# A change to a kernel

A Trainium2 kernel in raw Bass. Each change is traced through the code before it is run; then its result is given, and at the end why.

## The inputs

From the reference program:

~~~python
D_MODEL = 2048
BATCH = 1
SEQ = 256
DEPTH = 1
ATTN_WIDTH = D_MODEL // 2
ATTN_HEAD_DIM = 128
N_ATTN_HEADS = ATTN_WIDTH // ATTN_HEAD_DIM
SSM_WIDTH = D_MODEL - ATTN_WIDTH
SSM_HEAD_DIM = 64
N_SSM_HEADS = SSM_WIDTH // SSM_HEAD_DIM
N_SSM_GROUPS = 2
SSM_HEADS_PER_GROUP = N_SSM_HEADS // N_SSM_GROUPS
D_STATE = 128
SSM_CONV = 4
SSM_CHUNK = 256
SSM_CONV_CH = SSM_WIDTH + 2 * N_SSM_GROUPS * D_STATE
MOBA_BLOCK = 256
MOBA_TOPK = 3
MOBA_Q_CHUNK = 32
REL_BUCKETS = 32
REL_MAX_DIST = 128
FFN_DIM = 5632
FFN_CONV = 3
IN_COLS = 3 * ATTN_WIDTH + 2 * SSM_WIDTH + 2 * N_SSM_GROUPS * D_STATE + N_SSM_HEADS
EPS = 1e-6
GRID_W = 64
MEM_LEN = 256
NA_HEADS = 8
NA_HEAD_DIM = 128
NA_WIDTH = NA_HEADS * NA_HEAD_DIM
NA_ROWS_MAX = 8
NA_COLS = 16
MLA_HEADS = 8
MLA_Q_RANK = 512
MLA_KV_RANK = 256
MLA_NOPE_DIM = 128
MLA_ROPE_DIM = 64
MLA_V_DIM = 128
MLA_QK_DIM = MLA_NOPE_DIM + MLA_ROPE_DIM
MLA_WIDTH = MLA_HEADS * MLA_V_DIM
ROPE_THETA = 10000.0
Q_BLOCK = 128
X_HEADS = 4
def setup_inputs(seed=0):
    out = dict(first_inputs(seed))
    for name, value in second_inputs(seed + 1).items():
        if name != "x":
            out[name + "_2"] = value
    return out
def setup_inputs(seed=0):
    import zlib
    import numpy as np
    out = dict(_drawn_inputs(seed))
    spreads = {}
    factors = {'norm_mix_g': 2.761,
     'conv_ssm_b': 8.0,
     'd_skip': 4.111,
     'ssm_norm_g': 3.47,
     'norm_ffn_g': 3.278,
     'conv_ffn_b': 8.0,
     'ln_mix_2': 2.926,
     'q_norm_2': 8.0,
     'kv_norm_2': 4.916,
     'na_out_norm_2': 5.122,
     'mla_out_norm_2': 5.479,
     'ln_mem_2': 8.0,
     'mem_norm_2': 8.0,
     'ln_ffn_2': 5.037,
     'final_norm_2': 2.789}
    for name, (base, spread) in spreads.items():
        noise = np.random.default_rng([zlib.crc32(name.encode()), seed]).standard_normal(out[name].shape)
        drawn = base * np.exp(spread * noise) if base else spread * noise
        out[name] = __import__('jax').numpy.asarray(drawn.astype(out[name].dtype))
    for name, factor in factors.items():
        out[name] = (out[name] * factor).astype(out[name].dtype)
    return out
~~~

## The kernel

This version passes the check below. Parts that the changes do not touch are left out, as marked.

~~~python
from contextlib import ExitStack
import numpy as np
import concourse.bass as bass
from concourse import mybir
F32 = mybir.dt.float32
F32R = mybir.dt.float32r
I32 = mybir.dt.int32
ALU = mybir.AluOpType
ACT = mybir.ActivationFunctionType
AX_X = mybir.AxisListType.X
P = 128
D = 2048
S = 256
# ... lines 14 to 26 left out
GRID = 64
STREAM = [("xk", 16), ("xv", 16), ("xs", 8), ("dt", 1), ("bz", 12), ("qkv", 24), ("wb", 8), ("wa", 8), ("up", 88), ("down", 44),
# ... lines 29 to 35 left out
H0 = {k: 2 * v for k, v in T0.items()}
GROUPS = [("msum", 1), ("xk", 4), ("xv", 4), ("xs", 2), ("dt", 1), ("bz", 3), ("qkv", 6), ("wb", 4), ("wa", 4), ("up", 22), ("down", 2),
          ("win2", 8), ("uq", 3), ("rot", 1), ("ukv", 4), ("wa2", 4),
          ("wb2", 4), ("xq", 4), ("xo", 4), ("gu", 22), ("down2", 2)]
G0, _g = {}, 0
for _name, _n in GROUPS:
    G0[_name] = _g
# ... lines 43 to 46 left out
ADA_AT, ADA_TURN, ADA_LAST, ADA_SEM = [], [], [], []
_count, _user, _n = [0] * 5, [None] * 5, 0
for _end, _places in ADA_RINGS:
# ... lines 50 to 52 left out
        ADA_AT.append(_places[_i])
        ADA_TURN.append(_count[_i])
        ADA_LAST.append(_user[_i])
        ADA_SEM.append(_i)
        _user[_i] = _n + _k
# ... lines 58 to 67 stand in the diff
    _v += _n
NVEC = _v
CONST = [("tri", 256), ("after", 128), ("ident", 128), ("cos", 256), ("sin", 256), ("rot", 128), ("fold", 32)]
C0, _c = {}, 0
for _name, _n in CONST:
# ... lines 73 to 79 stand in the diff
    AL0[_name], TMP0[_name] = _a, _t
    _a += _n
    _t += _n * _ring
def al_before(name):
    return AL0[name]
def moba_at(u):
    return AL0["moba"] + u if u < 2 else AL0["moba2"] + u - 2
def tmp_before(name):
    return TMP0[name]
K0 = {"mem": 0, "mix": 4, "ffn": 8, "lnmix": 12, "qkv": 20}
NORM = {_n: _i + 1 for _i, _n in enumerate(["mem", "mix", "mixs", "moba", "ffn", "lnmix", "qkv", "na", "mla"])}
# ... lines 91 to 113 left out
def block_program(nc, stream, ada, xT, memT, vecs, consts, onehot, relb, rpb_dram, fin_row, out, rel_small,
                  rel_dram, k_dram, v_dram):
    ctx = ExitStack()
    with ctx:
        def sb(name, shape, dt=F32):
            return ctx.enter_context(nc.sbuf_tensor(name, shape, dt))
        def sem(name):
            return ctx.enter_context(nc.semaphore(name))
# ... lines 122 to 126 left out
        a_hi, a_lo = a_both[:, :, 0, :], a_both[:, :, 1, :]
# ... lines 128 to 135 left out
        vec = sb("vec", [P, NVEC])
# ... lines 137 to 143 left out
        def region(r, chunks=8, at=0):
            a = r * 2048 + at * S
            return arena[:, a:a + chunks * S].rearrange("p (c t) -> p c t", t=S)
# ... lines 147 to 156 left out
        tab_hot, tab_rel = arena[0:32, 6144:6656], arena[0:32, 6656:6664]
# ... lines 158 to 166 left out
        ps = ctx.enter_context(nc.psum_tensor("ps", [P, 8, 512], F32))
        tab_row = stage_v[0:8, 0:REL]
        dt_row = stage_v[0:16, REL:REL + S]
        def xtok(t, lo, n):
            half, at = lo // 512, lo % 512
            return stage_v[:, lo:lo + n] if t == 0 else v_r[:, half, 512 + at:512 + at + n]
        scratch = arena[:, 14336:15360]
        row_a, row_b, row_c = rstd[:, 0:S], rstd[:, S:2 * S], rstd[:, 2 * S:3 * S]
        def part(k):
            return stage_v[:, k * S:(k + 1) * S]
        def part2(k):
# ... lines 178 to 183 stand in the diff
            return small[:, 40 + 4 * i + t:41 + 4 * i + t]
        tok_v, tok_u = small[:, 16:18], small[:, 18:20]
        TOKENS = {"na": small[:, 20:22], "mla": small[:, 22:24], "lnmem": small[:, 24:26], "lnffn": small[:, 40:42]}
        def token(name, t):
            return TOKENS[name][:, t:t + 1]
# ... lines 189 to 192 left out
        def staging(k):
            at = k % 2 * 1024
            s = arena[:, 12288 + at:13312 + at] if k < 4 else work[:, at:at + 1024]
# ... lines 196 to 200 left out
        def tmp_of(k):
            return tmp[:, k % 2, :].rearrange("p (c t) -> p c t", t=S)
        def head_gain(h):
            return col("na_g", h) if h < 8 else col("mla_g", h - 8)
# ... lines 205 to 210 left out
        def operand_at(name, n):
            return 8 if name == "down" and n == 2 else n % 2 * 4
        def ada_part(p):
            return ps[:, 4 + 2 * p:6 + 2 * p, :].rearrange("p b n -> p (b n)")
# ... lines 215 to 220 stand in the diff
        ada_landed = [sem(f"ada_landed{i}") for i in range(5)]
        hi_ready, lo_ready = sem("hi_ready"), sem("lo_ready")
        half_used = sem("half_used")
        evac = [sem("evac0"), sem("evac1")]
        evac_b = sem("evac_b")
        ones_ready = sem("ones_ready")
# ... lines 227 to 229 left out
        tmp_ready, ah_ready, al_ready = sem("tmp_ready"), sem("ah_ready"), sem("al_ready")
        hid_ready, hs_ready, hl_ready = sem("hid_ready"), sem("hs_ready"), sem("hl_ready")
        silu_ready, tap_ready = sem("silu_ready"), sem("tap_ready")
        scr_stored, rel_landed = sem("scr_stored"), sem("rel_landed")
        rel_ps, rel_row = sem("rel_ps"), sem("rel_row")
# ... lines 235 to 241 left out
        c_ready = sem("c_ready")
# ... lines 243 to 264 left out
        def col(name, i=0, n=1):
            return vec[:, V0[name] + i:V0[name] + i + n]
        def const(name, a=0, b=None):
            width = dict(CONST)[name]
            return con[:, C0[name] + a:C0[name] + (width if b is None else b)]
        def acc(G):
            return ps[:, 2 * (G % 2):2 * (G % 2) + 2, :].rearrange("p b (c t) -> p (b c) t", t=S)
# ... lines 272 to 281 left out
        def ada_slot(n):
            at = ADA_AT[n] - 15360
            return arena[:, ADA_AT[n]:ADA_AT[n] + 1024] if at < 0 else work[:, 3072 + at:4096 + at]
        def head_out(u, chunks):
            if chunks == 1:
                return ps[:, 6 + u % 2:7 + u % 2, 0:S]
            return acc(u)[:, 0:chunks, :]
# ... lines 289 to 298 left out
        def _(sp):
            def stream_tile(t, first=False, i=None, step=4):
                if not first:
                    sp.wait_ge(lo_ready, 2 * t - 2 * RAW + 2 if i is None else i * 2 * step + (2 * t - 2 * RAW + 2))
                sp.dma_start(raw[:, t % RAW], stream[t if i is None else i * step + t])\
                  .then_inc(raw_landed[t % RAW], 16)
            def ada_row(n):
                if ADA_LAST[n] is not None:
# ... lines 307 to 311 left out
                if ADA_AT[n] == 15360 and n < ADA_Q + 4:
                    sp.wait_ge(al_ready, al_before("mix") + 4)
                if n == ADA_X:
                    sp.wait_ge(r_ready, NORM["mixs"])
# ... lines 316 to 349 left out
            with sp.Fori(0, 8) as g:
                for s in range(8):
                    stream_tile(101 + s, i=g, step=8)
# ... lines 353 to 384 left out
        def _(pool):
            pool.memset(ones[:, :], 1.0).then_inc(ones_ready, 1)
            def low_part(h, i=None):
                pool.wait_ge(hi_ready, h + 1 if i is None else i * 8 + (h + 1))
                pool.tensor_tensor(w_lo[:, h % SLOTS], raw_half(h), w_hi[:, h % SLOTS].bitcast(F32),
                                   ALU.subtract).then_inc(lo_ready, 1)
# ... lines 391 to 396 left out
        def _(act):
            def hi(h, base):
                n = base if h is None else h + base
                tile_slot = (base // 2) % 4
                count = 16 * (base // 8 + 1)
                if h is None and base == 0:
                    act.wait_ge(first_landed, 16)
                else:
                    act.wait_ge(raw_landed[tile_slot], count if h is None else h * 2 + count)
                if h is not None or base >= SLOTS:
# ... lines 407 to 414 left out
            def gained(dst, src, gain, n=4):
                for j in range(n):
                    ins = act.activation(dst[:, j, :], src[:, j, :], ACT.Copy, scale=gain(j))
                return ins
# ... lines 419 to 424 left out
            def operand(name, q, at, free):
                k = tmp_before(name) + q
                act.wait_ge(tmp_ready, k + 1)
                act.wait_ge(half_used, free)
                act.copy(a_hi[:, at:at + 4, :], tmp_of(k)).then_inc(ah_ready, 1)
            def load_bias(u, kind, h):
                slot = bias[:, u % 2, :]
                if kind == "moba":
# ... lines 433 to 437 left out
            def exp_head(u):
                act.wait_ge(max_ready, u + 1)
                src = logit[:, u % 2, :] if u < 16 else ps[:, 4 + u % 2, :]
                for qt in range(2):
                    ins = act.activation(prob[:, u % 2, keys(u, qt)], src[:, keys(u, qt)],
                                         ACT.Exp, bias=small[:, 4 * (u % 2) + qt:4 * (u % 2) + qt + 1],
                                         scale=1.0 if u < 16 else 192 ** -0.5,
                                         accum_out=small[:, 8 + 4 * (u % 2) + qt:9 + 4 * (u % 2) + qt])
                ins.then_inc(exp_done, 1)
                if u < 6:
                    load_bias(u + 2, "moba", u + 2)
                elif 8 <= u < 14:
# ... lines 450 to 452 left out
                n = 512 if u >= 8 else 384
                act.copy(probT[:, u % 2, 0:n], ps[:, 6 + u % 2, 0:n]).then_inc(pt_copied, 1)
            def head_operand(u, queries, at, gain, free):
                act.wait_ge(o_ready, u + 1)
                o = ps[:, 6 + u % 2, 0:S]
# ... lines 458 to 476 stand in the diff
            act.dma_start(con[:, :], consts).then_inc(s_const, 16)
            def spill_out(g):
                G = G0["xk"] + g
                act.wait_ge(evac[G % 2], G // 2 + 1)
                act.dma_start(k_dram[g] if g < 4 else v_dram[g - 4], stage(g)).then_inc(spill[g], 16)
            def mix_operand(q):
                k = tmp_before("mix") + q
                act.wait_ge(xr_ready, q + 1)
                t = tmp_of(k)
                for j in range(4):
                    c = 4 * q + j
                    ins = act.activation(t[:, j, :], t[:, j, :], ACT.Identity, bias=mod[:, 1, c:c + 1],
                                         scale=mod[:, 0, c:c + 1])
                ins.then_inc(tmp_ready, 1)
                operand("mix", q, 4 * q, 58 + 2 * q)
            for h in range(2, 64):
                hi(None, h + 3)
                if h == 3:
                    square2(2, memory[:, 8:12, :])
                if h == 4:
                    square2(3, memory[:, 12:16, :])
# ... lines 498 to 500 left out
                if h in (29, 31, 33, 35):
                    q = (29, 31, 33, 35).index(h)
                    act.wait_ge(s_res[q], 16)
                    square2(K0["mix"] + q, res_quad(q))
                if h in (44, 50, 57):
# ... lines 506 to 511 left out
                    for t in range(2):
                        ins = act.activation(st[:, t, :], acc_tok(G)[:, t, :], ACT.Copy, scale=tok(0, t))
# ... lines 514 to 525 left out
            for t in range(2):
                ins = act.activation(st[:, t, :], acc_tok(G)[:, t, :], ACT.Copy, scale=tok(0, t))
# ... lines 528 to 539 left out
            def first_taps(name, g, j, par):
                act.wait_ge(half_used, H0[name] + 8 * g + 8)
                for c in range(4):
                    act.activation(conv[:, par, c, :], acc(G0[name] + g)[:, c, :], ACT.Identity,
                                   scale=col("cs_w", 4 * (4 * j + c) + 3), bias=col("cs_b", 4 * j + c))\
# ... lines 545 to 567 left out
            act.activation(dts[:, 3, 0:16], col("alog", 0, 16), ACT.Exp).then_inc(dt_exp, 1)
            his(hb + 16, 3)
            for j in range(2):
# ... lines 571 to 574 left out
                act.activation(z_r[:, 4 * j:4 * j + 4, :], acc(G), ACT.Silu).then_inc(evac[G % 2], 1)
# ... lines 576 to 579 left out
            def qkv_out(g):
# ... lines 581 to 587 left out
                if g < 4:
                    act.copy(region(0, 16)[:, 4 * g:4 * g + 4, :], acc(G)).then_inc(evac[G % 2], 1)
# ... lines 590 to 592 left out
            def mixs_high(q):
                act.wait_ge(y_scaled, q + 1)
                act.wait_ge(half_used, hq + 46 + 2 * q)
                act.copy(a_hi[:, 8 + 4 * q:12 + 4 * q, :], z_r[:, 4 * q:4 * q + 4, :]).then_inc(ah_ready, 1)
# ... lines 597 to 611 left out
            def segment_in(h):
# ... lines 613 to 615 left out
                for r, row in ((seg_hi, 4), (seg_lo, 5)):
                    act.activation(r[:, h % 2, 0:S], tri, ACT.Copy, scale=dts[:, row, h:h + 1])
# ... lines 618 to 682 left out
            act.activation(row_b, ps[:, 4, 0:S], ACT.Ln, scale=1.0 / D, bias=small[:, 36:37]).then_inc(log_ready, 1)
            act.wait_ge(log_ready, 1)
            act.activation(row_a, row_b, ACT.Exp, scale=-0.5).then_inc(root_ready, 1)
# ... lines 686 to 692 left out
            def ffn_silu(g, i=None):
                act.wait_ge(taps_ready, g + 1 if i is None else i * 2 + (g + 1))
                act.activation(conv[:, g % 2, 0:2, :], conv[:, g % 2, 0:2, :], ACT.Silu).then_inc(silu_ready, 1)
            def hidden_high(name, n):
# ... lines 697 to 701 left out
                act.copy(a_hi[:, a:a + 4, :], hidden[:, 4 * quad:4 * quad + 4, :]).then_inc(hs_ready, 1)
# ... lines 703 to 728 left out
            def with_gain(name, q, gain):
                if q >= 2:
                    act.wait_ge(al_ready, al_before(name) + q - 1)
                k = tmp_before(name) + q
                gained(tmp_of(k), res[:, 4 * q:4 * q + 4, :], gain).then_inc(tmp_ready, 1)
# ... lines 734 to 737 left out
            def fin_squares(q):
                square2(K0["lnmix"] + 2 * q, res_quad(q))
                act.wait_ge(sq2_ready, K0["lnmix"] + 2 * q + 1)
                gained(res_quad(q), res_quad(q), lambda j: col("fin_g", 4 * q + j)).then_inc(fg_ready, 1)
# ... lines 742 to 765 left out
            gained(ckv_r[:, 0:4, :], ckv_r[:, 0:4, :], lambda j: col("q_g", j)).then_inc(tmp_ready, 1)
# ... lines 767 to 788 left out
            gained(ckv_r[:, 4:6, :], ckv_r[:, 4:6, :], lambda j: col("kv_g", j), 2).then_inc(tmp_ready, 1)
# ... lines 790 to 812 left out
            def side(i):
                if i == 2:
                    act.wait_ge(tmp_ready, t_qkv + 1)
                    act.wait_ge(half_used, hw2 + 58)
                    act.copy(a_hi[:, 8:12, :], ckv_r[:, 0:4, :]).then_inc(ah_ready, 1)
                if i == 3:
                    act.wait_ge(tmp_ready, t_qkv + 2)
                    act.wait_ge(half_used, hw2 + 59)
                    act.copy(a_hi[:, 12:14, :], ckv_r[:, 4:6, :]).then_inc(ah_ready, 1)
                if i in (14, 15):
# ... lines 823 to 827 left out
                    for t in range(2):
                        ins = act.activation(v2_r[:, t, 512 * j:512 * j + 512], acc_tok(G)[:, t, :], ACT.Copy,
                                             scale=tok(1, t))
# ... lines 831 to 850 left out
            act.wait_ge(al_ready, al_before("mla") + 8)
# ... lines 852 to 864 left out
            def turned_high(name, q, free):
                act.wait_ge(quad_turned, (4 if name == "lnffn" else 0) + q + 1)
                act.wait_ge(half_used, free)
                gained(a_hi[:, 4 * q:4 * q + 4, :], quad_turned_at(q), lambda j: col(name + "_g", 4 * q + j)).then_inc(ah_ready, 1)
# ... lines 869 to 888 left out
            def exp_x(u):
                act.wait_ge(max_ready, u + 1)
                for qt in range(2):
                    ins = act.activation(prob[:, u % 2, qt * S:(qt + 1) * S], ps[:, 4, qt * S:(qt + 1) * S],
                                         ACT.Exp, bias=small[:, 4 * (u % 2) + qt:4 * (u % 2) + qt + 1],
                                         scale=512 ** -0.5,
# ... lines 895 to 903 left out
            def xo_high(q, src):
                act.wait_ge(half_used, hx + 26 + 2 * q)
                act.copy(a_hi[:, 4 * q:4 * q + 4, :], src).then_inc(ah_ready, 1)
# ... lines 907 to 948 left out
            def gate_silu(g, i=None):
                halves = hg + 8 * g + 8
                act.wait_ge(half_used, halves if i is None else i * 16 + halves)
                for t in range(2):
                    ins = act.activation(conv[:, g % 2, t, :], acc_tok(G0["gu"] + g)[:, t, 0:S], ACT.Silu,
                                         scale=tok(0, t))
# ... lines 955 to 961 left out
            def gate_two(g, i=None):
                h = None if i is None else i * 16
# ... lines 964 to 977 left out
            def fin2_square(q, t):
                at = 2048 + q % 2 * 1024 + 512 * t
                act.activation(work[:, at:at + 512], res_tok(q)[:, t, :], ACT.Square,
# ... lines 981 to 986 left out
            def fin2_scaled(t):
                act.wait_ge(fin_ready, t + 1)
                for q in range(2):
                    y = res_tok(q)[:, t, :]
                    act.activation(y, y, ACT.Copy, scale=fin_y[:, t:t + 1]).then_inc(out_scaled if q == 0 else out_own, 1)
# ... lines 992 to 1002 left out
                fin2_scaled(t)
        @block.tensor
        def _(pe):
            def wait_half(h, i=None, step=0):
                pe.wait_ge(lo_ready, h + 1 if i is None else i * step + (h + 1))
            def wait_high(h, i=None, step=0):
                pe.wait_ge(hi_ready, h + 1 if i is None else i * step + (h + 1))
            def half_T(h, out4, c0, first, last, chunks=4, i=None, step=0):
                def cols(k, f):
                    return slice(k * 512 + f * P, k * 512 + (f + 1) * P)
                wait_high(h, i, step)
                for k in range(2):
                    for f in range(chunks):
                        o, w = out4[:, f, :], cols(k, f)
                        pe.matmul(o, w_hi[:, h % SLOTS, w], a_hi[:, c0 + k, :], start=first and k == 0 and f % 2 == 0,
                                  stop=False, skip_group_check=True)
                        pe.matmul(o, w_hi[:, h % SLOTS, w], a_lo[:, c0 + k, :], start=False, stop=False,
                                  skip_group_check=True)
                wait_half(h, i, step)
                for k in range(2):
                    for f in range(chunks):
                        mm = pe.matmul(out4[:, f, :], w_lo[:, h % SLOTS, cols(k, f)], a_hi[:, c0 + k, :], start=False,
                                       stop=last and k == 1, skip_group_check=True)
                mm.then_inc(half_used, 1)
            def half_chunks(h, out2, c0, first, last, chunks_ready):
                wait_high(h)
                for k in range(2):
                    w = slice(k * 512, k * 512 + 512)
                    pe.wait_ge(fh_ready, chunks_ready + k)
                    for t in range(2):
                        pe.matmul(out2[:, t, :], a_hi[:, c0 + k, t * P:(t + 1) * P], w_hi[:, h % SLOTS, w],
                                  start=first and k == 0, stop=False, skip_group_check=True)
                    pe.wait_ge(fl_ready, chunks_ready + k)
                    for t in range(2):
                        pe.matmul(out2[:, t, :], a_lo[:, c0 + k, t * P:(t + 1) * P], w_hi[:, h % SLOTS, w],
                                  start=False, stop=False, skip_group_check=True)
                wait_half(h)
                for k in range(2):
                    w = slice(k * 512, k * 512 + 512)
                    for t in range(2):
                        mm = pe.matmul(out2[:, t, :], a_hi[:, c0 + k, t * P:(t + 1) * P], w_lo[:, h % SLOTS, w],
                                       start=False, stop=last and k == 1, skip_group_check=True)
                mm.then_inc(half_used, 1)
            def half_two(h, g, c0, first, last, i=None, step=0):
                def cols(k, f):
                    return slice(k * 512 + f * P, k * 512 + (f + 1) * P)
                wait_high(h, i, step)
                for k in range(2):
                    for f in range(4):
                        pe.matmul(acc_two(g)[:, f], w_hi[:, h % SLOTS, cols(k, f)], a_both[:, c0 + k],
                                  start=first and k == 0, stop=False, skip_group_check=True)
                wait_half(h, i, step)
                for k in range(2):
                    for f in range(4):
                        mm = pe.matmul(acc_two(g)[:, f, 0, :], w_lo[:, h % SLOTS, cols(k, f)],
                                       a_hi[:, c0 + k, :], start=False, stop=last and k == 1, skip_group_check=True)
                mm.then_inc(half_used, 1)
            def half_N(h, out2, c0, first, last, i=None, step=0):
                wait_high(h, i, step)
                for k in range(2):
                    for t in range(2):
                        w, a = slice(k * 512, k * 512 + 512), slice(t * P, (t + 1) * P)
                        pe.matmul(out2[:, t, :], a_hi[:, c0 + k, a], w_hi[:, h % SLOTS, w],
                                  start=first and k == 0, stop=False, skip_group_check=True)
                        pe.matmul(out2[:, t, :], a_lo[:, c0 + k, a], w_hi[:, h % SLOTS, w],
                                  start=False, stop=False, skip_group_check=True)
                wait_half(h, i, step)
                for k in range(2):
                    for t in range(2):
                        w, a = slice(k * 512, k * 512 + 512), slice(t * P, (t + 1) * P)
                        mm = pe.matmul(out2[:, t, :], a_hi[:, c0 + k, a], w_lo[:, h % SLOTS, w],
                                       start=False, stop=last and k == 1, skip_group_check=True)
                mm.then_inc(half_used, 1)
            def group_up(g, i=None):
                G, h0 = G0["up"] + g, H0["up"] + 8 * g
                n = G // 2
                pe.wait_ge(evac[G % 2], n if i is None else i + n)
                for s in range(8):
                    half_N(h0 + s, acc_up(g), 2 * s, s == 0, s == 7, i, 16)
            def al_quad(k):
                pe.wait_ge(al_ready, k)
            def group(kind, G, h0, al=None, i=None, chunks=4):
                n = G // 2
                pe.wait_ge(evac[G % 2], n if i is None else i + n) if (i is not None or n) else None
                for s in range(8):
                    if al is not None and s % 2 == 0:
                        al_quad(al + s // 2 + 1)
                    if kind == "T":
                        half_T(h0 + s, acc(G), 2 * s, s == 0, s == 7, chunks, i, 16)
                    else:
                        half_N(h0 + s, acc_tok(G), 2 * s, s == 0, s == 7, i, 16)
            def groups(kind, name, a, b, al=None):
                G, h = G0[name], H0[name]
                if al is not None:
                    group(kind, G + a, h + 8 * a, al)
# ... lines 1098 to 1106 left out
            def half_of(kind, name, n, per=8, c0=0, al=None):
                g, s = n // per, n % per
                G, h = G0[name] + g, H0[name] + n
                if s == 0:
                    pe.wait_ge(evac[G % 2], G // 2)
                if al is not None and s % 2 == 0:
                    al_quad(al + s // 2 + 1)
                if kind == "T":
                    half_T(h, acc(G), c0 + 2 * s, s == 0, s == per - 1)
                else:
                    half_N(h, acc_tok(G), c0 + 2 * s, s == 0, s == per - 1)
            def ada_sum(s, bank=7, at=0):
# ... lines 1119 to 1122 left out
                for r in range(4):
                    mm = pe.matmul(ps[32 * r:32 * r + 32, bank, at:at + 16], const("fold"), blocks[:, r, :],
# ... lines 1125 to 1136 left out
                    mm = pe.matmul(o[:, t:t + 1], part_[:, t * P:(t + 1) * P], ones[:, 0:1], start=True, stop=True,
                                   skip_group_check=True)
                mm.then_inc(r_summed, 1)
            def transposed(src, o):
                for t in range(2):
# ... lines 1142 to 1154 stand in the diff
                if n == 40:
                    pe.wait_ge(s_const, 16)
                    pe.wait_ge(row_ready, 1)
                    pe.wait_ge(fold_ready, 2)
                    transposed(row_c, ps[:, 7, S:2 * S])
                    ada_sum(0)
                if n == 43:
# ... lines 1162 to 1169 stand in the diff
            G, h = G0["dt"], H0["dt"]
            pe.wait_ge(evac[G % 2], G // 2)
            wait_half(h)
            wait_half(h + 1)
            o = acc_tok(G)[0:16, 0, 0:S]
            for k in range(16):
                w = slice(k * 16, (k + 1) * 16)
                pe.matmul(o, w_hi[:, h % 4, w], a_hi[:, k, :], start=k == 0, stop=False, skip_group_check=True)
                pe.matmul(o, w_hi[:, h % 4, w], a_lo[:, k, :], start=False, stop=False, skip_group_check=True)
                mm = pe.matmul(o, w_lo[:, h % SLOTS, w], a_hi[:, k, :], start=False, stop=k == 15,
# ... lines 1180 to 1187 left out
            for n in range(24):
# ... lines 1189 to 1192 left out
                half_of("T", "bz", n)
            def beside(a, b):
                for h in range(a, b):
                    n = h - H0["qkv"]
                    if n < 48:
                        half_of("T" if n < 32 else "N", "qkv", n)
                    else:
                        half_of("T", "wb", n - 48, 4, 8, al_before("mixs") if n < 52 else None)
# ... lines 1201 to 1232 left out
            def state_pair(c):
# ... lines 1234 to 1239 left out
                for t, (a, b, at) in enumerate([(0, S, 0), (S, S + P, P)]):
                    for h in (2 * c, 2 * c + 1):
                        lo = 64 * (h % 2)
                        mm = pe.matmul(head_state(c)[lo:lo + 64, at:S], xtok(t, h * 64, 64), mix_m[:, h % 4, a:b],
# ... lines 1244 to 1256 left out
            row_sums("mixs", (ps[:, 6, 0:S], [early(0)]), (ps[:, 6, S:2 * S], [early(1)]))
# ... lines 1258 to 1279 left out
            def bank_free(u):
                if u >= 2:
                    pe.wait_ge(al_ready, moba_at(u - 2) + 1 if u < 10 else al_before("na") + u - 9)
            def turn(u):
# ... lines 1284 to 1287 left out
                if u < 8:
                    for kt, qt in ((0, 0), (0, 1), (1, 1)):
                        at = keys(u, qt).start + kt * P
                        mm = pe.transpose(ps[:, 6 + u % 2, (kt + qt) * P:(kt + qt + 1) * P], prob[:, u % 2, at:at + P],
# ... lines 1292 to 1386 left out
            def down(name, hs0):
# ... lines 1388 to 1390 left out
                def step(half, n, i, first, last):
                    par = n % 2
                    base_n = base + 4 * n
                    pe.wait_ge(hl_ready, hs0 + n + 1 if i is None else i * 2 + (hs0 + n + 1))
# ... lines 1395 to 1410 left out
                def last_step(n):
                    pe.wait_ge(hl_ready, hs0 + n + 1)
                    for t in range(2):
                        a = slice(t * P, (t + 1) * P)
                        for s in range(4):
                            h, c0 = base + 4 * n + s, n % 2 * 4 + 2 * (s % 2)
# ... lines 1417 to 1459 left out
            def win2_half(n):
# ... lines 1461 to 1467 left out
                c0 = (2 * s + 8) % 16
# ... lines 1469 to 1602 left out
            def values_x(u):
# ... lines 1604 to 1607 left out
                if x == 3:
                    pe.wait_ge(al_ready, al_before("xo") + 3)
# ... lines 1610 to 1636 left out
        def _(dve):
# ... lines 1638 to 1641 left out
            def settle(extra=None):
                dve.wait_ge(dve_step, linked[0] if extra is None else extra + linked[0])
            def chunked(ap):
                return ap.rearrange("p (c t) -> p c t", t=S)
            def ada_narrow(n):
# ... lines 1647 to 1670 left out
                at = 32 * (hs % 2) + 16 * u
# ... lines 1672 to 1700 left out
            def fold_half(hs, sums):
                s, p = hs // 2, hs % 2
                at = 13312 if hs >= 10 else 12288 if hs == 8 else 11264
# ... lines 1704 to 1719 left out
                dve.tensor_tensor(mod[:, s, :], ps[:, bank, at:at + 16], col("b_ada", 16 * sl, 16), ALU.add)\
# ... lines 1721 to 1753 left out
            def low(name, q, at, src):
                dve.wait_ge(ah_ready, al_before(name) + q + 1)
                dve.tensor_tensor(a_lo[:, at:at + 4, :], src, a_hi[:, at:at + 4, :].bitcast(F32),
                                  ALU.subtract).then_inc(al_ready, 1)
            def low_of_ring(name, q, at):
                low(name, q, at, tmp_of(tmp_before(name) + q))
            def res_quad(q):
                return res[:, 4 * q:4 * q + 4, :]
            def token_scaled(name, q, n):
                if q >= 2:
                    dve.wait_ge(al_ready, al_before(name) + q - 1)
# ... lines 1765 to 1776 left out
            def quad_in(name, q):
                if q >= 2:
                    dve.wait_ge(al_ready, al_before(name) + q - 1)
                turned(res_tok(q), quad_turned_at(q)).then_inc(quad_turned, 1)
            def turned_low(name, q):
                dve.wait_ge(ah_ready, al_before(name) + q + 1)
                for j in range(4):
                    c = 4 * q + j
                    ins = dve.scalar_tensor_tensor(out=a_lo[:, c, :], in0=quad_turned_at(q)[:, j, :], scalar=col(name + "_g", c),
                                                   in1=a_hi[:, c, :].bitcast(F32), op0=ALU.mult, op1=ALU.subtract)
                ins.then_inc(al_ready, 1)
# ... lines 1788 to 1804 left out
            def out_rows(dst, G, row, halves, n=4):
                dve.wait_ge(half_used, halves)
                dve.tensor_tensor(dst, acc(G)[:, 0:n, :], over_chunks(row, n), ALU.mult).then_inc(evac[G % 2], 1)
            def tok_copy(at, n, src, width=2):
                dve.wait_ge(tok_ps, n)
                dve.tensor_copy(small[:, at:at + width],
# ... lines 1811 to 1846 left out
            def head_low(u, at, gain, n):
                dve.wait_ge(ah_ready, n)
                dve.scalar_tensor_tensor(out=a_lo[:, at, :], in0=ps[:, 6 + u % 2, 0:S], scalar=gain,
                                         in1=a_hi[:, at, :].bitcast(F32), op0=ALU.mult, op1=ALU.subtract)\
                   .then_inc(al_ready, 1)
# ... lines 1852 to 1854 left out
            def residual(q, src, halves, signal, gate=None):
                dve.wait_ge(half_used, halves)
                r = res[:, 4 * q:4 * q + 4, :]
                if gate is None:
# ... lines 1859 to 1865 left out
            def hidden_low(hs0, n):
                dve.wait_ge(hs_ready, hs0 + n + 1)
                quad, a = n % 11, operand_at("down" if hs0 == 0 else "down2", n)
                dve.tensor_tensor(a_lo[:, a:a + 4, :], hidden[:, 4 * quad:4 * quad + 4, :],
                                  a_hi[:, a:a + 4, :].bitcast(F32), ALU.subtract).then_inc(hl_ready, 1)
# ... lines 1871 to 1882 left out
            def convolve(dst, src, w, b, taps, signal, extra=None, first=None):
                if first is None:
# ... lines 1885 to 1887 left out
                for shift in range(1, taps):
                    if first is None or shift > 1:
                        settle(extra)
                    for c in range(4):
                        if first is not None and shift == 1:
                            dve.wait_ge(tap_ready, first + c // 2 * 2 + 2)
# ... lines 1894 to 1899 left out
            def conv_ssm(name, g, j, par):
                G = G0[name] + g
                dve.wait_ge(half_used, H0[name] + 8 * g + 8)
                convolve(conv[:, par], acc(G), lambda c, t: col("cs_w", 4 * (4 * j + c) + t),
                         lambda c: col("cs_b", 4 * j + c), 4, evac[G % 2], first=4 * j)
            G = G0["msum"]
# ... lines 1906 to 1916 stand in the diff
            dve.wait_ge(rel_ps, 1)
            settle()
            dve.tensor_copy(tab_row[:, 0:S], ps[0:8, 1, 0:S]).then_inc(rel_row, 1)
            add_up(2, early(2))
            add_up(3, early(3))
# ... lines 1922 to 1924 left out
            means("mem", (v, D))
# ... lines 1926 to 1932 left out
            for h in range(7, 64):
                if h % 8 == 0 and h <= 32:
                    g = h // 8 - 1
                    G = G0["xk"] + g
                    st = stage(g).rearrange("p (c t) -> p c t", t=S)
                    out_rows(st, G, row_c, h)
                if h in (30, 32, 34, 36):
                    q = (h - 30) // 2
                    add_up(K0["mix"] + q, early(q))
# ... lines 1942 to 1945 left out
                if h == 43:
                    means("mix", (ps[:, 6, 0:S], D))
# ... lines 1948 to 1951 left out
                if h in (45, 48):
                    q = (45, 48).index(h)
                    token_scaled("mix", q, q + 1)
                if h == 62:
                    low_of_ring("mix", 0, 0)
                    token_scaled("mix", 2, 3)
            low_of_ring("mix", 1, 4)
            token_scaled("mix", 3, 4)
            low_of_ring("mix", 2, 8)
            low_of_ring("mix", 3, 12)
# ... lines 1962 to 1974 left out
            for t in range(2):
                ins = dve.tensor_tensor(dts[:, 0, 16 * t:16 * t + 16], acc_tok(G)[:, 1, 16 * t:16 * t + 16],
                                        col("dtb", 0, 16), ALU.add)
# ... lines 1978 to 2019 left out
            dve.tensor_tensor(dts[:, 5, :], dts[:, 11, :], dts[:, 4, :], ALU.subtract).then_inc(dts_ready, 1)
# ... lines 2021 to 2038 left out
            def gate_y(c):
                dve.wait_ge(y_ready, 2 * c + 2)
                o = head_state(c)
                link(dve.scalar_tensor_tensor(out=o, in0=xs_r[:, c, :], scalar=col("dskip", c), in1=o,
# ... lines 2043 to 2064 left out
                ins = dve.scalar_tensor_tensor(out=z_r[:, c, :], in0=z_r[:, c, :], scalar=col("ssm_g", c),
                                               in1=ps[:, 7, g * S:(g + 1) * S], op0=ALU.mult, op1=ALU.mult)
# ... lines 2067 to 2093 left out
            dve.wait_ge(al_ready, moba_at(7) + 1)
# ... lines 2095 to 2163 left out
            def turn_up(g, i=None):
                G, halves = G0["up"] + g, H0["up"] + 8 * g + 8
                dve.wait_ge(half_used, halves if i is None else i * 16 + halves)
# ... lines 2167 to 2172 left out
                dve.wait_ge(evac[G % 2], G // 2 + 1 if i is None else i + (G // 2 + 1))
            def up_conv(g, i=None, extra=None):
                turn_up(g, i)
                if g >= 2:
                    dve.wait_ge(hid_ready, g - 1 if i is None else i * 2 + (g - 1))
# ... lines 2178 to 2183 left out
            def up_gate(g, i=None):
                base = 3 + g + 1
                dve.wait_ge(silu_ready, base if i is None else i * 2 + base)
# ... lines 2187 to 2322 left out
            def side(i):
                if i == 2:
                    low("qkv", 0, 8, ckv_r[:, 0:4, :])
                if i == 3:
                    dve.wait_ge(ah_ready, al_before("qkv") + 2)
                    dve.tensor_tensor(a_lo[:, 12:14, :], ckv_r[:, 4:6, :], a_hi[:, 12:14, :].bitcast(F32),
                                      ALU.subtract).then_inc(al_ready, 1)
# ... lines 2330 to 2505 left out
    both = np.stack([gate.reshape(k, -1, 256), value.reshape(k, -1, 256)], axis=2)
# ... lines 2507 to 2512 left out
    after = (p[:, None] > p[None, :]).astype(np.float32)
# ... lines 2514 to 2532 left out
def _near(rpb):
# ... lines 2534 to 2538 left out
    row, at = np.broadcast_arrays(7 + r - 2 * qt - q // GRID, np.clip(15 - c + k, 0, 30))
    return np.where(inside, rpb[:, row, at], np.float32(MASKED)).reshape(NH, P, 512)
def _layout(a):
# ... lines 2542 to 2568 left out
    parts = {"c": _cols(a["c"][0]), "b_ada": _cols(a["b_ada"][0]), "mix_g": _cols(a["norm_mix_g"][0]),
# ... lines 2570 to 2577 left out
             "dtb": np.tile(a["dt_bias"][0], (P, 1)), "alog": np.tile(a["a_log"][0], (P, 1))}
    vecs = np.concatenate([parts[n] for n, _ in VEC], axis=1)
# ... lines 2580 to 2600 left out
~~~

## The check

Each version is built for the chip and then run in the instruction-level simulator with its race detector on. The run must end, and the outputs must be finite and agree with the reference within bounds. A version can fail by a data race, a semaphore race, a deadlock, NaN or inf, wrong values, a read of memory that it has not written, or a refusal by the build. The simulator fills memory that was never written with NaN and refuses most reads of bytes that still belong to an earlier tile.

## Change 1, to the kernel above

~~~diff
--- before.py
+++ after.py
@@ -58,10 +58,10 @@
     _n = _end
 ADA_Z, ADA_Q, ADA_X = 80, 104, 144
 NARROW = 96
-VEC = [("c", 16), ("b_ada", 96), ("mix_g", 16), ("attn_g", 8), ("ssm_g", 8), ("cs_w", 48),
+VEC = [("c", 16), ("mem_g", 16), ("b_ada", 96), ("mix_g", 16), ("attn_g", 8), ("ssm_g", 8), ("cs_w", 48),
        ("cs_b", 12), ("dskip", 8), ("ffn_g", 16), ("cf_b", 88), ("cf_w", 264),
        ("fin_g", 16), ("lnmix_g", 16), ("q_g", 4), ("kv_g", 2), ("na_g", 8), ("mla_g", 8),
-       ("lnmem_g", 16), ("mem_g", 16), ("lnffn_g", 16), ("dtb", 16), ("alog", 16)]
+       ("lnmem_g", 16), ("lnffn_g", 16), ("dtb", 16), ("alog", 16)]
 V0, _v = {}, 0
 for _name, _n in VEC:
     V0[_name] = _v
@@ -73,7 +73,7 @@
     C0[_name] = _c
     _c += _n
 NCONST = _c
-SPLITS = [("mem", 4, 1), ("mix", 4, 1), ("moba", 2, 0), ("mixs", 2, 0), ("moba2", 6, 0), ("lnmix", 4, 1),
+SPLITS = [("mix", 4, 1), ("moba", 2, 0), ("mixs", 2, 0), ("moba2", 6, 0), ("lnmix", 4, 1),
           ("qkv", 2, 1), ("na", 8, 0), ("mla", 8, 0), ("lnmem", 4, 1), ("xo", 4, 0), ("lnffn", 4, 1)]
 AL0, TMP0, _a, _t = {}, {}, 0, 0
 for _name, _n, _ring in SPLITS:
@@ -178,6 +178,8 @@
             return scratch[:, k * S:(k + 1) * S]
         fin_ln = small[:, 48:64]
         fin_sq, fin_v, fin_u, fin_y = small[:, 48:56], small[:, 56:58], small[:, 58:60], small[:, 60:62]
+        def mem_scaled(k):
+            return ps[:, 4 + (k + 2) % 4, :].rearrange("p (c t) -> p c t", t=S)
         def res_tok(q):
             return res[:, 4 * q:4 * q + 4, :].rearrange("p (t c) n -> p t (c n)", t=2)
         def tok(i, t):
@@ -215,6 +217,7 @@
         def stage(g):
             return arena[:, g * 1024:(g + 1) * 1024]
         s_const, s_vec, first_landed = sem("s_const"), sem("s_vec"), sem("first_landed")
+        s_first_vec, mem_high, mem_low = sem("s_first_vec"), sem("mem_high"), sem("mem_low")
         s_res = [sem(f"s_res{q}") for q in range(4)]
         s_mem = [sem(f"s_mem{q}") for q in range(4)]
         raw_landed = [sem(f"raw_landed{i}") for i in range(RAW)]
@@ -458,19 +461,27 @@
                 act.activation(queries, o, ACT.Square).then_inc(hsq_ready, 1)
                 act.wait_ge(half_used, free)
                 act.activation(a_hi[:, at, :], o, ACT.Copy, scale=gain).then_inc(ah_ready, 1)
-            act.dma_start(vec[:, :], vecs).then_inc(s_vec, 16)
+            act.dma_start(vec[:, 0:32], vecs[:, 0:32]).then_inc(s_first_vec, 16)
             act.dma_start(tab_hot, onehot).then_inc(rel_landed, 16)
             act.dma_start(tab_rel, relb).then_inc(rel_landed, 16)
-            act.wait_ge(s_vec, 16)
+            act.wait_ge(s_first_vec, 16)
             act.activation(small[:, 16:32], col("c", 0, 16), ACT.Silu).then_inc(c_ready, 1)
             memory = region(0, 16)
+            def memory_pair(k):
+                if k >= 4:
+                    act.wait_ge(mem_low, k - 3)
+                for j in range(2):
+                    c = 2 * k + j
+                    act.activation(mem_scaled(k)[:, j, :], memory[:, c, :], ACT.Copy, scale=col("mem_g", c))
+                    ins = act.activation(a_hi[:, c, :], memory[:, c, :], ACT.Copy, scale=col("mem_g", c))
+                ins.then_inc(mem_high, 1)
             his(0, 1)
             for q in range(4):
                 act.wait_ge(s_mem[q], 16)
-                if q >= 2:
-                    act.wait_ge(al_ready, q - 1)
-                gained(tmp_of(q), memory[:, 4 * q:4 * q + 4, :], lambda j: col("mem_g", 4 * q + j)).then_inc(tmp_ready, 1)
-                operand("mem", q, 4 * q, 0)
+                memory_pair(2 * q)
+                memory_pair(2 * q + 1)
+                if q == 0:
+                    act.dma_start(vec[:, 32:NVEC], vecs[:, 32:NVEC]).then_inc(s_vec, 16)
                 his(1 + q, 1)
             square2(0, memory[:, 0:4, :])
             square2(1, memory[:, 4:8, :])
@@ -1142,13 +1153,14 @@
                     mm = pe.transpose(o[:, t * P:(t + 1) * P], src[:, t * P:(t + 1) * P], ident)
                 mm.then_inc(tok_ps, 1)
             ident = const("ident")
-            pe.wait_ge(ones_ready, 1)
-            pe.wait_ge(rel_landed, 32)
-            pe.matmul(ps[0:8, 1, 0:S], tab_rel, tab_hot[:, 0:S],
-                      start=True, stop=True).then_inc(rel_ps, 1)
             early4 = [early(k) for k in range(4)]
             for n in range(64):
-                if n == 7:
+                if n == 2:
+                    pe.wait_ge(rel_landed, 32)
+                    pe.matmul(ps[0:8, 1, 0:S], tab_rel, tab_hot[:, 0:S],
+                              start=True, stop=True).then_inc(rel_ps, 1)
+                if n == 8:
+                    pe.wait_ge(ones_ready, 1)
                     row_sums("mem", (ps[:, 7, 0:S], early4))
                 if n == 8:
                     pe.wait_ge(rel_row, 1)
@@ -1162,8 +1174,10 @@
                     row_sums("mix", (ps[:, 6, 0:S], early4))
                 if n == 62:
                     ada_sum(1)
+                if n < 8:
+                    pe.wait_ge(mem_low, n + 1)
                 if n < 32:
-                    half_of("T", "xk", n, al=al_before("mem") if n < 8 else None)
+                    half_of("T", "xk", n)
                 else:
                     half_of("N", "xv", n - 32)
             groups("T", "xs", 0, 2, al=al_before("mix"))
@@ -1906,11 +1920,14 @@
             dve.engine_nop().then_inc(evac[G % 2], 1)
             link(dve.memset(tab_row[:, S:REL], MASKED))
             dve.memset(small[:, 36:37], EPS)
+            dve.wait_ge(c_ready, 1)
+            for k in range(8):
+                dve.wait_ge(mem_high, k + 1)
+                dve.tensor_tensor(a_lo[:, 2 * k:2 * k + 2, :], mem_scaled(k), a_hi[:, 2 * k:2 * k + 2, :].bitcast(F32),
+                                  ALU.subtract).then_inc(mem_low, 1)
+            dve.wait_ge(mem_low, 8)
             dve.wait_ge(s_vec, 16)
             dve.tensor_tensor(fin_ln, col("fin_g", 0, 16), col("lnmix_g", 0, 16), ALU.mult)
-            dve.wait_ge(c_ready, 1)
-            for q in range(4):
-                low_of_ring("mem", q, 4 * q)
             add_up(0, early(0))
             add_up(1, early(1))
             ada_rows(2)
~~~

### Trace

1. Hunks in order.
 - `VEC`: `mem_g` moves to columns 16:32, directly after `c`. `NVEC` is unchanged.
 - `SPLITS`: `("mem", 4, 1)` goes, which moves `AL0` and `TMP0`.
 - `mem_scaled(k)`: a new view of PSUM banks 4 to 7.
 - Semaphores: `s_first_vec`, `mem_high`, `mem_low`.
 - ScalarE: `vec` is loaded in two DMAs. `memory_pair` replaces `gained` plus `operand`.
 - TensorE: the relative-bias matmul moves to n == 2 and the `mem` row sums to n == 8. `mem_low` waits are added for n < 8, and the `al` argument goes.
 - VectorE: eight subtractions out of PSUM, then `s_vec` and `fin_ln`.

2. `VEC` and the split DMA. `c` is 0:16, `mem_g` is 16:32 and `b_ada` starts at 32. The first DMA brings 0:32 and the second 32:NVEC, with no gap or overlap. The host side uses `[parts[n] for n, _ in VEC]`, so the data follows the new order. `col("c", 0, 16)` and `col("mem_g", c)` with c up to 15 stay below 32, and `act.wait_ge(s_first_vec, 16)` precedes both.

3. Who waits for the second DMA? ScalarE used to wait `s_vec` itself, and no printed line has it do so now. VectorE waits `s_vec, 16` before `fin_ln`. ScalarE's first printed read beyond column 32 is `col("cs_w", ...)` in `first_taps`, long after `mix_operand` has waited `xr_ready` for VectorE's scaled stream, which comes from `token_scaled("mix", ...)`, and after `operand` has waited `half_used` of 58 and more. Halves 16 and up need `evac` from `out_rows`, which VectorE issues after its `s_vec` wait. The chain DMA, VectorE, TensorE, ScalarE orders the reads. VectorE's `b_ada` reads come after its own wait. Each semaphore has one DMA in flight and is waited at the full 16, which is what the Trainium skill (DMA page) asks for.

4. Counters. Without `mem`, `al_before("mix")` is 0 instead of 4, and the four increments each of `al_ready`, `ah_ready` and `tmp_ready` go too. `moba_at`, `operand`, `low`, `token_scaled` and the SP wait `al_before("mix") + 4` all use the tables. `tmp_before` shifts by 4, so `k % 2` keeps its parity. The printed uses of `al_before("mem")` and `low_of_ring("mem", ...)` are removed. Some users of these counters are in left-out lines; the printed ones agree.

5. PSUM slots. `(k + 2) % 4` gives k = 0, 1, 2, 3 → banks 6, 7, 4, 5, and k = 4 to 7 → 6, 7, 4, 5. The view is [P, 2, 256] fp32, one full bank. The write is 4-byte, so it is legal for ScalarE.
 - Can ScalarE write a bank that VectorE reads? k = 4 waits `mem_low, 1`, which is the end of the read of pair 0 in bank 6. k = 7 waits 4, the end of pair 3 in bank 5. VectorE reads pair k only after `mem_high, k + 1`, put on the last activation of the pair. Different pairs inside a window of four are in different banks, and different banks do not collide.
 - `ins.then_inc` sits on the fourth activation only. The skill's PSUM page states ScalarE's queue is strict FIFO and that engine-attached updates fire at completion, so the earlier writes are covered.

6. VectorE's instruction: `in0=mem_scaled(k)` in PSUM, `in1` in SBUF, output `a_lo` in SBUF. That is one PSUM tensor input, the permitted number. Shapes are [P, 2, 256] on all three. `a_hi` receives the rounded value of the same product that the bank holds in full, so the difference is the low part as before.

7. Other users of banks 4 to 7. `ada_part` covers them, and `ada_rows(2)` comes after `dve.wait_ge(mem_low, 8)` on VectorE. Since `mem_low` 8 follows `mem_high` 8, ScalarE's writes are finished as well. The `mem` row sums write `ps[:, 7, 0:S]`. At n == 7 TensorE waits `mem_low, 8`, and the row sums now come at n == 8, after it. Pair 5 in bank 7 and every other pair is read by then. At the old place, before the wait of n == 7, only pair 6 would have been assured; the new place is at least as late. `square2` is issued after pair 7; its target is in left-out lines, so no claim rests on it.

8. TensorE operands. Half n for n = 0 reads chunks 0 and 1, which is pair 0; the wait is `mem_low, 1`. For n = 3: chunks 6 and 7, wait 4. For n = 7: chunks 14 and 15, wait 8. The wait on `mem_low` also covers `a_hi`, because VectorE waited `mem_high` first. From n = 8 all 16 chunks are ready. Their next overwrite is `operand("mix", q, 4 * q, 58 + 2 * q)`, whose halves are past the last reader: half 57 is the last to read chunks 0 to 3.

9. Relative bias at n == 2. `xk` has G = 1, so `acc(1)` is banks 2 and 3; bank 1 is first needed by G = 2 at n == 8. `start=True` in bank 1 clears no bits of banks 2 and 3. VectorE's copy waits `rel_ps, 1`, and n == 8 waits `rel_row, 1` before half 8. `tab_hot` lies at arena 6144, and the printed writer of that range is `stage(6)`, filled only when `xv` finishes its third group; that is far beyond n == 2.

10. Is there a cycle?
 - VectorE waits `c_ready`, then `mem_high, 1`. ScalarE gives `c_ready` before the pairs and the first four pairs have no `mem_low` wait. Pair 4 needs `mem_low` 1, and VectorE has it. `s_vec` is started after pairs 0 and 1.
 - ScalarE's `his(4, 1)` comes in the q = 3 trip and may need half 0 used. Half 0 needs only `mem_low` 1 and its own high and low parts.
 - VectorE's `rel_ps` wait needs halves 0 and 1 done being issued; those need `mem_low` 1 and 2, already given. The matmul also needs `rel_landed, 32`, whose DMAs start before the pairs.
 - The row sums at n == 8 need `square2(2)` and `square2(3)` at ScalarE h = 3 and 4, after `hi(6)` and `hi(7)`, which need about four halves used. Halves up to 7 do not need the row sums. Half 8 follows them, and `evac[0] >= 1` is given by `engine_nop`. G = 3 needs `evac[1]` from `out_rows` at h = 8, whose `half_used` 8 and `row_c` are both reachable.

 No cycle appears.

11. `ones_ready` moves to n == 8. The printed matmuls on `ones` before that are none: `half_T` and the relative-bias matmul do not use it, and the row sums follow the wait.

12. Overwrite of `memory`: `stage(0)` is arena 0:1024, written after the means. The means need the squares, which ScalarE issues after all pairs on its FIFO. The memory reads are therefore over.

13. Weighing. No fault was found in the printed lines. The riskiest access is the row-sum write into bank 7, which held pairs 1 and 5; `pe.wait_ge(mem_low, n + 1)` at n = 7 closes it. Next is the unwaited `s_vec` on ScalarE, closed through VectorE's wait. What remains is the target of `square2` and the left-out counter users. The forecast is a pass.

Verdict before the run: it passes the check (chance of passing: 82 in 100).

### Result

The version passed the check. It also gave the right result on a Trainium2 chip.

## Why change 1 passed

A near version failed with a data race:

~~~text
PsumBankConflict: PSUM bank conflict (core 0): DVE READ(ps) and the earlier Activation WRITE(ps) both use PSUM bank 6, partitions 0-31, and nothing orders them: the earlier instruction is Activation instruction #8 and engine DVE is only synchronized with Activation instructions through #7.
Prior Instruction I-1042 : ACT Activation out=[dt.float32@ps_set+3328:[[4096, 128], [1, 256]]] in=[dt.float32@arena_set+256:[[15360, 128], [1, 256]], 0, dt.float32@vec_set+17:[[714, 128], [1, 1]], 0] func=ActivationFunctionType.Copy 
[cut]
~~~

From that version to this one (the hunks that bear on the fault; 2 others are left out):

~~~diff
--- before.py
+++ after.py
@@ -179,7 +179,6 @@
         fin_ln = small[:, 48:64]
         fin_sq, fin_v, fin_u, fin_y = small[:, 48:56], small[:, 56:58], small[:, 58:60], small[:, 60:62]
-        def mem_scaled(c):
-            at = 4 + c // 2 % 2 + 2 * (c // 4 % 2 == 0)
-            return ps[:, at, c % 2 * S:c % 2 * S + S]
+        def mem_scaled(k):
+            return ps[:, 4 + (k + 2) % 4, :].rearrange("p (c t) -> p c t", t=S)
         def res_tok(q):
             return res[:, 4 * q:4 * q + 4, :].rearrange("p (t c) n -> p t (c n)", t=2)
@@ -469,12 +468,17 @@
             act.activation(small[:, 16:32], col("c", 0, 16), ACT.Silu).then_inc(c_ready, 1)
             memory = region(0, 16)
+            def memory_pair(k):
+                if k >= 4:
+                    act.wait_ge(mem_low, k - 3)
+                for j in range(2):
+                    c = 2 * k + j
+                    act.activation(mem_scaled(k)[:, j, :], memory[:, c, :], ACT.Copy, scale=col("mem_g", c))
+                    ins = act.activation(a_hi[:, c, :], memory[:, c, :], ACT.Copy, scale=col("mem_g", c))
+                ins.then_inc(mem_high, 1)
             his(0, 1)
             for q in range(4):
                 act.wait_ge(s_mem[q], 16)
-                if q >= 2:
-                    act.wait_ge(mem_low, 4 * q - 4)
-                for c in range(4 * q, 4 * q + 4):
-                    act.activation(mem_scaled(c), memory[:, c, :], ACT.Copy, scale=col("mem_g", c))
-                    act.activation(a_hi[:, c, :], memory[:, c, :], ACT.Copy, scale=col("mem_g", c)).then_inc(mem_high, 1)
+                memory_pair(2 * q)
+                memory_pair(2 * q + 1)
                 if q == 0:
                     act.dma_start(vec[:, 32:NVEC], vecs[:, 32:NVEC]).then_inc(s_vec, 16)
@@ -1920,9 +1922,9 @@
             dve.memset(small[:, 36:37], EPS)
             dve.wait_ge(c_ready, 1)
-            for c in range(16):
-                dve.wait_ge(mem_high, c + 1)
-                dve.tensor_tensor(a_lo[:, c, :], mem_scaled(c), a_hi[:, c, :].bitcast(F32), ALU.subtract)\
-                   .then_inc(mem_low, 1)
-            dve.wait_ge(mem_low, 16)
+            for k in range(8):
+                dve.wait_ge(mem_high, k + 1)
+                dve.tensor_tensor(a_lo[:, 2 * k:2 * k + 2, :], mem_scaled(k), a_hi[:, 2 * k:2 * k + 2, :].bitcast(F32),
+                                  ALU.subtract).then_inc(mem_low, 1)
+            dve.wait_ge(mem_low, 8)
             dve.wait_ge(s_vec, 16)
             dve.tensor_tensor(fin_ln, col("fin_g", 0, 16), col("lnmix_g", 0, 16), ALU.mult)
~~~

The riskiest place is a PSUM bank shared by two chunks while ScalarE fills it and VectorE reads it. Now `mem_scaled(k)` gives a whole pair one bank (k = 0, 1, 2, 3 in banks 6, 7, 4, 5, then again). `ins.then_inc(mem_high, 1)` stands after the pair's fourth activation, and VectorE waits `mem_high, k + 1` before it reads. ScalarE returns to a bank only after `act.wait_ge(mem_low, k - 3)`.

The near version signalled after each chunk. Its `at` put chunks 0 and 1 both in bank 6. After chunk 0's increment VectorE could read the first half of bank 6 while ScalarE wrote the second half.

The message fits: offset 3328 is 6 * 512 + 256, the input is `arena` +256, and the gain is `vec` +17, which is `mem_g` at 16 plus 1. So the unordered write is chunk 1, Activation #8, with VectorE synchronized only through #7. The read is not named, but is likely that of chunk 0.

The columns do not overlap. The deciding rule is in the message and in the Trainium skill's PSUM page: two engines must be ordered per bank and quadrant, not per address. That page measures colliding accesses as a chip error. The near version on a chip: not run.

The trace in hindsight. The forecast was right. Step 5 decided it: one bank per pair, the increment on the fourth activation, and `mem_low, k - 3` before reuse.

One false statement, in step 7: "only pair 6 would have been assured". At the old place the wait for n == 6 is `mem_low, 7`, which assures seven pairs, 0 through 6.

Step 13 ranks the row-sum write into bank 7 first; the near run shows that the handoff of step 5 was the fragile one. Step 4 on left-out counter users, step 10 on `SLOTS` and step 12 on the means rested partly on left-out lines. The pass settles these for the simulator, along with the unwaited `s_vec` on ScalarE; the chip run gave right values.

To carry over. When a handoff from ScalarE to VectorE goes through PSUM, check that each signal comes after the last write to the whole bank, not just to the columns being read, and that the bank's next write waits for that read.
